# A change to a kernel

A Trainium2 kernel in raw Bass. Each change is traced through the code before it is run; then its result is given, and at the end why.

## The inputs

From the reference program:

~~~python
D_MODEL = 1024
BATCH = 1
SEQ = 256
DEPTH = 1
CHUNK = 64
EPS = 1e-6
A_HEADS = 16
A_HEAD_DIM = 64
A_WIDTH = A_HEADS * A_HEAD_DIM
LEFT_CHUNKS = 8
BAND = (LEFT_CHUNKS + 1) * CHUNK
REL_CLIP = 128
SSM_INNER = 2 * D_MODEL
SSM_HEAD_DIM = 64
SSM_HEADS = SSM_INNER // SSM_HEAD_DIM
SSM_GROUPS = 4
SSM_HPG = SSM_HEADS // SSM_GROUPS
SSM_STATE = 128
CONV_WIDTH = 4
CONV_CH = SSM_INNER + 2 * SSM_GROUPS * SSM_STATE
DT_MIN = 0.001
DT_MAX = 0.1
MEM_LEN = 256
X_HEADS = 4
X_HEAD_DIM = 256
X_WIDTH = X_HEADS * X_HEAD_DIM
N_BRANCH = 3
IN_SPLITS = (
    A_WIDTH,
    2 * A_WIDTH,
    3 * A_WIDTH,
    3 * A_WIDTH + SSM_INNER,
    3 * A_WIDTH + SSM_INNER + CONV_CH,
    3 * A_WIDTH + SSM_INNER + CONV_CH + SSM_HEADS,
    3 * A_WIDTH + SSM_INNER + CONV_CH + SSM_HEADS + X_WIDTH,
)
IN_COLS = 3 * A_WIDTH + SSM_INNER + CONV_CH + SSM_HEADS + X_WIDTH + N_BRANCH * D_MODEL
N_EXPERTS = 32
TOP_K = 4
D_EXPERT = D_MODEL
SWIGLU_LIMIT = 7.0
SWIGLU_ALPHA = 1.702
~~~

The reference program's inputs, by name, type and shape:

~~~text
x: float32 [1, 256, 1024]
mem: float32 [1, 256, 1024]
norm_mix: float32 [1, 1024]
w_in: float32 [1, 1024, 12320]
a_q_gain: float32 [1, 64]
a_k_gain: float32 [1, 64]
a_rel_bias: float32 [1, 16, 257]
conv_w: float32 [1, 4, 3072]
conv_b: float32 [1, 3072]
dt_bias: float32 [1, 32]
a_log: float32 [1, 32]
d_skip: float32 [1, 32]
ssm_norm: float32 [1, 2048]
norm_mem: float32 [1, 1024]
w_mem_kv: float32 [1, 1024, 2048]
x_q_gain: float32 [1, 256]
x_k_gain: float32 [1, 256]
w_br_a: float32 [1, 1024, 1024]
w_br_b: float32 [1, 2048, 1024]
w_br_c: float32 [1, 1024, 1024]
w_out: float32 [1, 1024, 1024]
norm_ffn: float32 [1, 1024]
w_router: float32 [1, 1024, 32]
b_router: float32 [1, 32]
w_gate: float32 [1, 32, 1024, 1024]
b_gate: float32 [1, 32, 1024]
w_up: float32 [1, 32, 1024, 1024]
b_up: float32 [1, 32, 1024]
w_down: float32 [1, 32, 1024, 1024]
b_down: float32 [1, 32, 1024]
~~~

## The kernel

This version passes the check below. Parts that the changes do not touch are left out, as marked.

~~~python
from contextlib import ExitStack
import concourse.bass as bass
from concourse import mybir
P = 128
F32 = mybir.dt.float32
F32R = mybir.dt.float32r
BF16 = mybir.dt.bfloat16
I32 = mybir.dt.int32
U32 = mybir.dt.uint32
ALU = mybir.AluOpType
ACT = mybir.ActivationFunctionType
AX = mybir.AxisListType.X
EPS = 1e-6
D = 1024
T = 256
TT = T // P
KC = D // P
NB = 512
A_HEADS, A_DIM = 16, 64
X_HEADS, X_DIM = 4, 256
MEM = 256
CHUNK = 64
REL_CLIP = 128
INNER = 2048
GROUPS, STATE, SSM_HEADS, SSM_DIM = 4, 128, 32, 64
GW = INNER // GROUPS
CONV_CH = INNER + 2 * GROUPS * STATE
CONV_T = CONV_CH // P
TAPS = 4
EXPERTS, TOP_K = 32, 4
BLK = 64
PASSES = T // BLK
LIMIT, ALPHA = 7.0, 1.702
MASKED = -1e30
LEAST = -87.0
RSQRT_SEED = 1597463007.0
SKEW = T + P
# ... lines 38 to 42 left out
BLOCKS = ([("xbc", 0), ("xbc", 1), ("q", 0), ("xbc", 2), ("xbc", 3), ("q", 1), ("xbc", 4), ("xbc", 5)]
# ... lines 44 to 49 left out
BLOCK_AT = {b: n for n, b in enumerate(BLOCKS)}
QUARTERS = 4
UNITS = QUARTERS * len(BLOCKS)
HALVES = 3
SPLITS = 4
GATES = ("gb", "ga", "gc")
def block_groups():
    out = []
    for name, i in BLOCKS:
        if name == "bb":
            if i % 2 == 1:
                out += [(name, i // 2, h) for h in range(2)]
        else:
            out += [(name, i, h) for h in range(2)]
    return out
GEMM = block_groups()
GEMM_AT = {g: n for n, g in enumerate(GEMM)}
def first(name, i=0):
    return QUARTERS * BLOCK_AT[(name, i)]
def block_end(name, i):
    return first(name, 2 * i + 1 if name == "bb" else i) + QUARTERS
def schedule():
    extra = [[] for _ in range(UNITS + 2)]
    def at(w, *step):
        extra[w].append(step)
# ... lines 75 to 115 left out
        w, of = k0 + 3 * u, (u, u // TT, u % TT)
# ... lines 117 to 129 left out
    def norm_of_heads(name, squares, sums, root, scale=()):
        for t in range(TT):
            at(squares[t], "square", name, t)
            at(sums[t], "headsum", name, t)
        at(root, "headnorm", name)
        for t, w in enumerate(scale):
            at(w, "headscale", name, t)
# ... lines 137 to 154 left out
    for slot in range(X_HEADS + 2):
# ... lines 156 to 169 left out
    for turn in range(5):
# ... lines 171 to 182 left out
N_UNITS = GROUPS * TT
POOL_UNITS = [w for w in range(QUARTERS - 1, UNITS, QUARTERS)
              if not first("z", 0) <= w < block_end("v", 1) and w < first("ba", 0)]
SCHED = schedule()
MISC_GROUPS = {"memT": 1, "hT": 1, "headT": 2, "scores2": 2, "probsT2": 2, "values2": 1, "scores": 1, "probsT": 1, "values": 1, "xsT": 1, "dtT": 1, "dt": 1, "cs": 1, "cb": 1,
               "yT": 2, "mergedT": 2, "outT": 2}
def misc_index():
    at, n = {}, 0
    for step in SCHED:
        at[step] = n
        n += MISC_GROUPS.get(step[0], 0)
        if step[0] == "ssm":
            n += 1 + step[3]
    at["tail"] = n
    at["places"] = n + TT
    at["end"] = n + 2 * TT
    return at
MISC_AT = misc_index()
def values_end(m):
    return MISC_AT[("values", m, m - A_HEADS)] + 1
def ssm_end(u):
    return MISC_AT[("ssm", u, u // TT, u % TT)] + 1 + u % TT
def hybrid_block_kernel(nc, x, mem, g_mix, w_in, w_dt, a_gains, rel_rev, conv_w, conv_b, dt_bias, a_log, d_skip,
                        g_ssm, g_mem, w_mem_kv, x_gains, w_br_a, w_br_b, w_br_c, w_out, norm_ffn, w_router,
                        b_router, w_gate, b_gate, w_up, b_up, w_down, b_down, bias_dram, out):
    with ExitStack() as ctx:
        def sb(name, shape, dt=F32):
            return ctx.enter_context(nc.sbuf_tensor(name, shape, dt))
        sems = {}
        def sem(name):
            if name not in sems:
                sems[name] = ctx.enter_context(nc.semaphore(name))
            return sems[name]
        REGION = 2048
        N_REGIONS = 14
        PART = 2 * NB
        WEIGHTS_END = N_REGIONS * REGION + HALVES * REGION + SPLITS * 2 * PART
        LOWER = 3 * D // 2
        ARENA = WEIGHTS_END + LOWER + P - SSM_HEADS
        base = (nc.sbuf_base + 31) // 32 * 32
        sb("arena", [P, ARENA + 8])
        def placed(name, shape, dt, offset):
            return nc.alloc_sbuf_tensor_at(name, shape, dt, offset=base + 4 * offset)
        S = placed("regions", [P, N_REGIONS + 7, REGION], F32, 0)
        SR = placed("regions_r", [P, N_REGIONS, REGION], F32R, 0)
        halves = placed("halves", [P, HALVES, 4, NB], F32, N_REGIONS * REGION)
        splits = placed("splits", [P, SPLITS, 2, 2, NB], F32R, (N_REGIONS + HALVES) * REGION)
        def by_token(i):
            return S[:, i].rearrange("p (t d) -> p t d", t=TT)
        def by_channel(i):
            return S[:, i].rearrange("p (c t) -> p c t", c=KC)
        def split_pair(hi, lo):
            return [SR[:, r].rearrange("p (c t) -> p c t", c=KC) for r in (hi, lo)]
# ... lines 236 to 268 left out
        after = sb("after", [P, P])
# ... lines 270 to 308 left out
        over = stat[:, 64:68]
# ... lines 310 to 335 left out
        TURNED = {"yT": (ybT, gssm_sb), "memT": (memT, gmem_sb), "hT": (hT, gain1_sb)}
        NORMS = {"q": (q_raw, A_HEADS, rs_q, 0), "k": (k_raw, A_HEADS, ss_h, 1), "kx": (kx_raw, X_HEADS, ss_h, 2),
# ... lines 338 to 351 left out
        NPAD = PASSES * EXPERTS + 1
# ... lines 353 to 357 left out
        ps = ctx.enter_context(nc.psum_tensor("ps", [P, 8, NB], F32))
        GEMM_BANKS, EXP_BANK, MISC_BANKS = (0, 1, 2, 3), 7, (4, 5, 6)
        ACC, D_BANK = (0, 1, 2, 3), 7
        X_BANK = MISC_BANKS[MISC_AT["places"] % 3]
        G_BANK, U_BANK = (bank for bank in MISC_BANKS if bank != X_BANK)
        gemm_taken = sem("gemm_taken")
        gain2_landed = sem("gain2_landed")
        misc_ready, misc_taken = sem("misc_ready"), sem("misc_taken")
        exp_ready, exp_taken = sem("exp_ready"), sem("exp_taken")
        landed = [sem(f"half_landed{k}") for k in range(HALVES)]
        bias_landed = [sem(f"bias_landed{k}") for k in range(4)]
        hi_ready, lo_ready, lo_ready_pool = sem("rounded"), sem("rest_by_vector"), sem("rest_by_pool")
        unit_used = sem("quarter_used")
        SLOTS, LOADS = 5, 3
        MATRICES = EXPERTS * LOADS
        ROUND, ROUNDS = 5, 5
        AHEAD, TURNS = 4, ROUND * LOADS // SLOTS
        HALVED = MATRICES - 2 * LOADS
        FIRST_PIECES = (3, 3, 4, 4, 4)
        e_landed = [sem(f"expert_landed{k}") for k in range(SLOTS)]
        e_done = [sem("gate_done"), sem("up_done"), sem("down_done")]
        LAST_PIECES = [((0, 4), (4, 8))] * 4 + [((0, 4), (4, 6), (6, 7), (7, 8)), ((0, 4), (4, 6), (6, 8))]
        piece_landed = [[sem(f"last_landed{k}{n}") for n in range(len(LAST_PIECES[k]))] for k in range(2 * LOADS)]
        again_landed = [sem(f"again_landed{k}") for k in range(LOADS)]
        def landings(slot, turn):
            return 16 * (FIRST_PIECES[slot] + 2 * min(turn, 2) + max(turn - 2, 0))
        MISC_END = MISC_AT["end"]
        COUNT_BANK = EXP_BANK
        GEMM_END = len(GEMM)
        def pool_rests(n):
            return sum(w < n for w in POOL_UNITS)
        def quarter(w):
            m = w // 2
            return halves[:, m % HALVES, 2 * (w % 2):2 * (w % 2) + 2], splits[:, w % SPLITS, 0], splits[:, w % SPLITS, 1]
        def weight_src(name, i):
            def rows(w, c0):
                return w.rearrange("(c p) n -> p c n", p=P)[:, :, c0:c0 + NB]
            if name in ("mk", "mv"):
                return rows(w_mem_kv, (0 if name == "mk" else D) + i * NB)
            if name in ("bc", "ba", "wo"):
                return rows({"bc": w_br_c, "ba": w_br_a, "wo": w_out}[name], i * NB)
            if name == "bb":
                return w_br_b[(i % 2) * D:(i % 2 + 1) * D].rearrange("(c p) n -> p c n", p=P)[
                    :, :, (i // 2) * NB:(i // 2 + 1) * NB]
            c0 = {"q": Q0, "k": K0, "v": V0, "z": Z0, "xbc": XBC0, "qx": QX0,
                  "ga": GATE0, "gb": GATE0 + D, "gc": GATE0 + 2 * D}[name]
            return rows(w_in, c0 + i * NB)
        def interleaved(v):
            return v.rearrange("q (p c) -> q c p", c=4)
        def expert_src(k, e):
            return (w_gate, w_up, w_down)[k][e].rearrange("(p c) n -> p c n", p=P)
        def hidden_of(v, h):
            return v.rearrange("p (m g q) -> p g m q", g=2, q=4)[:, h]
        def bias_of(h):
            return bass.AP(tensor=bias_dram.tensor, offset=h * SKEW, ap=[[1, P], [1, T]])
        def backwards(v):
            (lanes, rows), (step, n) = v.ap
            return bass.AP(tensor=v.tensor, offset=v.offset + step * (n - 1), ap=[[lanes, rows], [-step, n]])
        block = ctx.enter_context(nc.Block())
        @block.sync
        def _(sp):
            def load(m):
                name, i = BLOCKS[m // 2]
                if m >= HALVES:
                    done = 2 * (m - HALVES) + 2
                    sp.wait_ge(lo_ready, done - pool_rests(done))
                    if pool_rests(done):
                        sp.wait_ge(lo_ready_pool, pool_rests(done))
                sp.dma_start(halves[:, m % HALVES], weight_src(name, i)[:, 4 * (m % 2):4 * (m % 2) + 4])\
                    .then_inc(landed[m % HALVES], 16)
            def matrix_load(m, c0=0, c1=KC, signal=None):
                slot, chunks = m % SLOTS, slice(c0, c1)
                sp.dma_start(eslots[slot][:, chunks], expert_src(m % LOADS, m // LOADS)[:, chunks])\
                    .then_inc(signal or e_landed[slot], 16)
            def bias_loads():
                for n, rows in enumerate((b_gate, b_up, b_down)):
                    sp.dma_start(bias_raw[:, 256 * n:256 * (n + 1)], rows.rearrange("e (q c) -> (e q) c", q=4))\
                        .then_inc(sem("bias_landed_raw"), 16)
            def place_bias():
                sp.wait_ge(sem("bias_split"), 5)
                for r in range(3):
                    for q in range(4):
                        sp.dma_start(bias_parts[EXPERTS * r:EXPERTS * (r + 1), :, 256 * q:256 * (q + 1)],
                                     bias_cuts[r][q:P:4].rearrange("e (n c) -> e n c", n=3)).then_inc(sem("bias_placed"), 16)
            sp.dma_start(x_in[:, 0], x[0, 0:P]).then_inc(sem("x_landed0"), 16)
            sp.dma_start(gain1_rows, g_mix.rearrange("(c p) -> c p", p=P)).then_inc(sem("gain_landed"), 16)
            for m in range(2 * len(BLOCKS)):
                if m == 2 * BLOCK_AT[("xbc", 3)]:
                    sp.wait_ge(sem("rel_reversed"), 2)
# ... lines 447 to 458 left out
                if m == 2 * BLOCK_AT[("gc", 1)]:
                    sp.wait_ge(misc_ready, values_end(A_HEADS + X_HEADS - 1))
                    matrix_load(0, 0, 2)
                    matrix_load(4, 6, 8)
                if m == 2 * BLOCK_AT[("bc", 1)]:
                    sp.wait_ge(unit_used, first("ba", 1) + 4)
                    matrix_load(1, 2, 6)
                if m == 2 * BLOCK_AT[("wo", 0)]:
                    place_bias()
# ... lines 468 to 470 left out
                if m == 2 * BLOCK_AT[("ba", 1)]:
                    sp.wait_ge(unit_used, first("mv", 1) + 4)
                    matrix_load(2, 0, 2)
                    matrix_load(1, 6, 8)
                if m == 2 * BLOCK_AT[("ba", 1)] + 1:
                    sp.wait_ge(misc_ready, MISC_AT[("headT", "qx", 1)] + 2)
                    matrix_load(0, 2, 6)
            sp.wait_ge(unit_used, first("bc", 1) + 4)
            matrix_load(0, 6, 8)
            matrix_load(1, 0, 2)
            for done, c0 in ((UNITS - 4, 4), (UNITS - 2, 6), (UNITS, 2)):
                sp.wait_ge(lo_ready, done - pool_rests(done))
                sp.wait_ge(lo_ready_pool, pool_rests(done))
                matrix_load(2, c0, c0 + 2)
            for q in range(QUARTERS):
                sp.wait_ge(unit_used, UNITS - 3 + q)
                matrix_load(3, 2 * q, 2 * q + 2)
            matrix_load(4, 0, 2)
            sp.wait_ge(sem("logits_ready"), TT)
            matrix_load(4, 2, 4)
            sp.wait_ge(sem("h2_ready"), 2 * TT)
            sp.wait_ge(sem("x_opened"), 2 * TT)
            matrix_load(4, 4, 6)
            for m in range(SLOTS, 3 * SLOTS):
                freed = m - SLOTS
                sp.wait_ge(sem("half_done"), freed + 1)
                matrix_load(m, 0, 4)
                sp.wait_ge(e_done[freed % LOADS], freed // LOADS + 1)
                matrix_load(m, 4, 8)
            def round_loads(j, n0, n1):
                for n in range(n0, n1):
                    m, freed = 3 * SLOTS + n, 2 * SLOTS + n
                    sp.wait_ge(e_done[freed % LOADS], j * ROUND + freed // LOADS + 1)
                    sp.dma_start(eslots[m % SLOTS], expert_src(m % LOADS, j * ROUND + m // LOADS))\
                        .then_inc(e_landed[m % SLOTS], 16)
            with sp.Fori(0, ROUNDS) as j:
                round_loads(j, 0, ROUND * LOADS)
            for k in range(2 * LOADS):
                m = HALVED + k
                sp.wait_ge(e_done[(m - SLOTS) % LOADS], (m - SLOTS) // LOADS + 1)
                for n, (c0, c1) in enumerate(LAST_PIECES[k]):
                    matrix_load(m, c0, c1, piece_landed[k][n])
            sp.wait_ge(sem("passes_known"), 1)
            n_pass = sp.value_load(npass_i[0:1, 0:1], min_val=1, max_val=PASSES)
            with sp.If(n_pass > 1):
                with sp.Fori(1, n_pass) as b:
                    with sp.Fori(0, EXPERTS) as e:
                        for k in range(LOADS):
                            sp.wait_ge(sem("down_done"), b * EXPERTS + e)
                            sp.dma_start(eslots[k], expert_src(k, e)).then_inc(again_landed[k], 16)
            for t in range(TT):
# ... lines 522 to 525 left out
        def _(pool):
# ... lines 527 to 553 left out
            pool.dma_start(wr_sb[:], w_router.rearrange("(c p) n -> p c n", p=P)).then_inc(small, 16)
            for j, row in enumerate((dt_bias, a_log, d_skip, b_router)):
                pool.dma_start(head_rows[:, j], row.partition_broadcast(P)).then_inc(small, 16)
            pool.dma_start(gain2_sb[:], norm_ffn.rearrange("(c p) -> p c", p=P),
                           allow_slow_non_contiguous=True).then_inc(gain2_landed, 16)
            pool.dma_start(gain2_rows[:], norm_ffn.rearrange("(p c) -> p c", p=P)).then_inc(gain2_landed, 16)
            for step in SCHED:
                kind = step[0]
                if kind == "rest" and step[1] in POOL_UNITS:
                    w = step[1]
                    raw, hi, lo = quarter(w)
# ... lines 565 to 569 left out
        def _(act):
            roots = [0]
            def root(width):
                roots[0] += 1
                act.wait_ge(sem("variance"), roots[0])
                act.activation(root_out[:, 0:width], root_in[:, 0:width], ACT.Sqrt).then_inc(sem("root_ready"), 1)
            def exp_group(i):
                act.wait_ge(exp_ready, i + 1)
            def load_bias(h):
                act.dma_start(bias4[:, h % 4], bias_of(h)).then_inc(bias_landed[h % 4], 16)
# ... lines 580 to 591 left out
            for step in SCHED:
# ... lines 593 to 601 left out
                elif kind in TURNED:
                    pair, gain = TURNED[kind]
                    if step[1] == 0 and kind == "hT":
                        act.wait_ge(sem("gain_ready"), 1)
                    elif step[1] == 0:
# ... lines 607 to 614 left out
                elif kind == "mergedT":
                    for k in range(MISC_GROUPS[kind]):
# ... lines 617 to 619 left out
                        act.activation(mergedT[0][:, 2 * c2:2 * c2 + 2],
                                       ps[:, MISC_BANKS[n_misc % 3], :].rearrange("p (c t) -> p c t", c=2), ACT.Copy)\
                            .then_inc(sem(kind + "_rounded"), 1)
                elif kind == "take" and step[1] == "wo":
                    i = step[2]
                    cols = slice(i * NB, (i + 1) * NB)
                    for h in range(2):
                        act.wait_ge(gemm_taken, GEMM_AT[("wo", i, h)] + 1)
                        act.wait_ge(sem("br_merged"), 12)
                        act.activation(tmp[:, h], x_sb[:, h, cols], ACT.Square, accum_out=ss_part[:, 2 * i + h:2 * i + h + 1])\
                            .then_inc(sem("out_squares"), 1)
                elif kind == "take" and step[1:] != ("bc", 1):
                    name, i = step[1:]
                    cols = slice(i * NB, (i + 1) * NB)
# ... lines 634 to 785 left out
            n_pass = act.value_load(npass_i[0:1, 0:1], min_val=1, max_val=PASSES)
            def expert(i, ahead=True):
                act.wait_ge(sem("g_ready"), i + 1)
                act.activation(sg_sb, g_sb, ACT.Sigmoid, scale=ALPHA).then_inc(sem("sg_ready"), 1)
                act.wait_ge(sem("hot_wT_ready"), i + 1)
                act.activation(hot_wT, ps[:, D_BANK, 0:T].rearrange("p (t j) -> p t j", t=TT),
                               ACT.Copy).then_inc(sem("scatter_ready"), 1)
                if ahead:
                    act.wait_ge(sem("rows_gathered"), i + 1)
                    act.wait_ge(sem("gu_ready"), i + 1)
                    act.activation(rows_sb, ps[:, X_BANK, :], ACT.Copy).then_inc(sem("rows_copied"), 1)
                act.wait_ge(sem("actT_out"), i + 1)
                act.activation(actT.rearrange("p c j -> p (c j)"), ps[:, G_BANK, :], ACT.Copy)\
                    .then_inc(sem("actT_ready"), 1)
# ... lines 800 to 812 left out
        def _(dve):
            chain = [0]
            def link(ins):
                chain[0] += 1
                ins.then_inc(sem("vector_chain"), 1)
                dve.wait_ge(sem("vector_chain"), chain[0])
            misc = [0]
            roots = [0]
            def group():
                misc[0] += 1
                dve.wait_ge(misc_ready, misc[0])
                return MISC_BANKS[(misc[0] - 1) % 3]
            def variance(dst, src, width):
                roots[0] += 1
                dve.tensor_scalar(root_in[:, 0:dst.shape[1]], src, 1.0 / width, EPS, ALU.mult, ALU.add)\
                    .then_inc(sem("variance"), 1)
            def inverse_root(dst):
                n = dst.shape[1]
                v, r = root_in[:, 0:n], root_out[:, 0:n]
                dve.wait_ge(sem("root_ready"), roots[0])
                link(dve.reciprocal(dst, r))
                link(dve.tensor_tensor(r, dst, v, ALU.mult))
                link(dve.tensor_tensor(r, r, dst, ALU.mult))
                link(dve.tensor_scalar(r, r, -0.5, 1.5, ALU.mult, ALU.add))
                return dve.tensor_tensor(dst, dst, r, ALU.mult)
            def rstd(dst, src, width):
                variance(dst, src, width)
                link(inverse_root(dst))
# ... lines 841 to 869 left out
            for step in SCHED:
# ... lines 871 to 958 left out
                elif kind == "scores2":
                    p = step[1]
                    for j in range(2):
# ... lines 962 to 974 left out
                        for t, (lo, hi) in enumerate(((0, P), (P, 3 * P))):
                            chain[0] += 1
                            dve.tensor_reduce(mx[:, t:t + 1], sc[:, lo:hi], AX, ALU.max).then_inc(sem("vector_chain"), 1)
                        dve.wait_ge(sem("vector_chain"), chain[0])
                        dve.tensor_scalar(nmx[:, j], mx, -1.0, None, ALU.mult).then_inc(sem("maxima"), 1)
# ... lines 980 to 1001 left out
                elif kind == "scores":
# ... lines 1003 to 1007 left out
                    for t, (lo, hi) in enumerate(bounds):
                        dve.tensor_scalar(sc[:, lo:hi], ps[:, b, lo:hi], rs_qx[:, t * X_HEADS + h:t * X_HEADS + h + 1], None, ALU.mult)\
                            .then_inc(*((sem("vector_chain"), 1) if t == 0 else (misc_taken, 1)))
                    dve.wait_ge(sem("vector_chain"), chain[0])
                    dve.wait_ge(misc_taken, misc[0])
                    for t, (lo, hi) in enumerate(bounds):
                        chain[0] += 1
                        dve.tensor_reduce(mx[:, t:t + 1], sc[:, lo:hi], AX, ALU.max).then_inc(sem("vector_chain"), 1)
                    dve.wait_ge(sem("vector_chain"), chain[0])
                    dve.wait_ge(sem("exp_out"), 2 * m - 2)
# ... lines 1018 to 1098 left out
                elif kind == "dt":
# ... lines 1100 to 1105 left out
                    dve.scalar_tensor_tensor(out=dtw[:, 1], in0=dtw[:, 0], scalar=-1.0, in1=dtw[:, 0],
                                             op0=ALU.mult, op1=ALU.max).then_inc(sem("dt_abs"), 1)
                elif kind == "dt_log":
                    dve.wait_ge(sem("dt_exp"), 1)
# ... lines 1110 to 1112 left out
                elif kind == "dt_sum":
# ... lines 1114 to 1123 left out
                    link(dve.scalar_tensor_tensor(out=a_sb, in0=dt_sb, scalar=-1.0,
                                                  in1=a_head[:].unsqueeze(1).to_broadcast([P, TT, SSM_HEADS]),
                                                  op0=ALU.mult, op1=ALU.mult))
                    dve.tensor_scalar(a_sb, a_sb, LEAST, None, ALU.max).then_inc(sem("a_ready"), 1)
                    dve.wait_ge(sem("a_ready"), 1)
                    for t in range(TT):
# ... lines 1130 to 1193 left out
                elif kind == "bias":
# ... lines 1195 to 1198 left out
                    else:
                        dve.wait_ge(sem("bias_split"), turn)
                    if turn % 2 == 0:
                        ins = dve.tensor_copy(cut, bias_raw)
# ... lines 1203 to 1262 left out
            def add_out(t):
                n = GEMM_AT[("wo", 1, t)]
                if t == 0:
                    dve.wait_ge(sem("wo_first_tile"), 1)
                else:
                    dve.wait_ge(unit_used, UNITS)
                dve.tensor_tensor(x_sb[:, t, NB:2 * NB], x_sb[:, t, NB:2 * NB], ps[:, GEMM_BANKS[n % 4], :], ALU.add)\
                    .then_inc(gemm_taken, 1)
            def take_xT(t):
                b = group()
                dve.tensor_copy(xT[:, 4:8, t * P:(t + 1) * P], ps[:, b, :].rearrange("p (c t) -> p c t", c=4))\
                    .then_inc(misc_taken, 1)
            def left_to_scalar():
                misc[0] += 1
                dve.wait_ge(misc_taken, misc[0])
            def norm_begin(t):
                dve.wait_ge(sem("out_squares"), TT + t + 1)
                link(dve.tensor_tensor(ss_2[:, t:t + 1], ss_part[:, t:t + 1], ss_part[:, TT + t:TT + t + 1], ALU.add))
                variance(rs_2[:, t:t + 1], ss_2[:, t:t + 1], D)
# ... lines 1282 to 1297 left out
            def find_first(t):
                b = group()
                dve.wait_ge(sem("chosen_ready"), t + 1)
                dve.tensor_tensor(part[:, t], ps[:, b, 0:EXPERTS], chosen[:, t], ALU.mult).then_inc(misc_taken, 1)
                dve.wait_ge(misc_taken, misc[0])
                dve.tensor_scalar(hot[:, t], iota1[:], part[:, t, 0:1], None, ALU.is_equal)\
                    .then_inc(sem("hot_ready"), 1)
            def column(i):
                return slice(i, i + 1) if isinstance(i, int) else bass.ds(i, 1)
            def find(i):
                for t in range(TT):
                    dve.tensor_scalar(hot[:, t], iota_j[:], place4[:, t, column(i)], None, ALU.is_equal)\
                        .then_inc(sem("hot_ready"), 1)
            def take_gathered(n):
                dve.wait_ge(sem("gather_ready"), n)
                dve.tensor_tensor(xgT, ps[:, X_BANK, :].rearrange("p (c j) -> p c j", c=KC),
                                  gain2_rows[:].unsqueeze(2).to_broadcast([P, KC, BLK]), ALU.mult)\
                    .then_inc(sem("xg_ready"), 1)
            def take_turned(n):
                dve.wait_ge(sem("gather_ready"), n)
                dve.tensor_tensor(xgT.rearrange("p (h c) j -> p h c j", h=2),
                                  ps[:, X_BANK, :].rearrange("p (c h j) -> p h c j", c=4, h=2),
                                  gain2_rows[:].rearrange("p (h c) -> p h c", h=2).unsqueeze(3)
                                  .to_broadcast([P, 2, 4, BLK]), ALU.mult).then_inc(sem("xg_ready"), 1)
            def take_pick(i):
                dve.wait_ge(sem("picks_ready"), 3)
                dve.tensor_copy(pick[0:96], picks[0:96, column(i)].to_broadcast([96, BLK])).then_inc(sem("pick_ready"), 1)
# ... lines 1325 to 1336 left out
            dve.wait_ge(sem("counts_ready"), 1)
            dve.tensor_reduce(cmax, ps[:, COUNT_BANK, 0:EXPERTS], AX, ALU.max).then_inc(sem("counts_taken"), 1)
            dve.wait_ge(sem("counts_taken"), 1)
            link(dve.tensor_scalar(over, steps_b[:], cmax, None, ALU.is_lt))
# ... lines 1341 to 1363 left out
            n_pass = dve.value_load(npass_i[0:1, 0:1], min_val=1, max_val=PASSES)
            def expert(i, ahead=True, picked=False):
                if not picked:
                    take_pick(i)
                for t in range(TT):
                    dve.tensor_scalar(hot_w[:, t], iota2[:], place4[:, t, column(i)], weight4[:, t, column(i)],
                                      ALU.is_equal, ALU.mult).then_inc(sem("hot_w_ready"), 1)
                if ahead:
                    dve.wait_ge(sem("gather_ready"), i + 1)
                    find(i + 1)
                dve.wait_ge(sem("gate_done"), i + 1)
                dve.tensor_scalar(g_sb, ps[:, G_BANK, :], LIMIT, None, ALU.min).then_inc(sem("g_ready"), 1)
                dve.wait_ge(sem("sg_ready"), i + 1)
                dve.wait_ge(sem("g_ready"), i + 1)
                dve.tensor_tensor(gu_sb, g_sb, sg_sb, ALU.mult).then_inc(sem("gu_ready"), 1)
                dve.wait_ge(sem("up_done"), i + 1)
                dve.tensor_scalar(u_sb, ps[:, U_BANK, :], LIMIT, -LIMIT, ALU.min, ALU.max).then_inc(sem("u_ready"), 1)
                dve.wait_ge(sem("u_ready"), i + 1)
                dve.wait_ge(sem("gu_ready"), i + 1)
                dve.scalar_tensor_tensor(out=act_sb.rearrange("q (c p) -> q c p", c=4),
                                         in0=interleaved(u_sb), scalar=1.0, in1=interleaved(gu_sb),
                                         op0=ALU.add, op1=ALU.mult).then_inc(sem("act_ready"), 1)
                if ahead:
                    take_turned(i + 2)
                dve.wait_ge(sem("down_done"), i + 1)
                dve.tensor_copy(yb, ps[:, D_BANK, :]).then_inc(sem("yb_ready"), 1)
# ... lines 1390 to 1405 left out
        def _(pe):
            misc = [0]
            def group():
                n = misc[0]
                misc[0] += 1
                if n >= 3:
                    pe.wait_ge(misc_taken, n - 2)
                return MISC_BANKS[n % 3]
            def exp_bank(n):
                if n >= 1:
                    pe.wait_ge(exp_taken, n)
                return EXP_BANK
            def turn(dst, src):
                return pe.transpose(dst, src, ident[:])
            def by_columns(src, c2):
                b = group()
                for j in range(2):
                    for t in range(TT):
                        last = turn(ps[:, b, j * T + t * P:j * T + (t + 1) * P],
                                    src(t)[:, (2 * c2 + j) * P:(2 * c2 + j + 1) * P])
                last.then_inc(misc_ready, 1)
            def three_passes(out, lhs, rhs, start, stop):
                pe.matmul(out, lhs[0], rhs[0], start=start, stop=False, skip_group_check=True)
                pe.matmul(out, lhs[1], rhs[0], start=False, stop=False, skip_group_check=True)
                return pe.matmul(out, lhs[0], rhs[1], start=False, stop=stop, skip_group_check=True)
            def router(t, half):
                for c in range(4 * half, 4 * half + 4):
                    last = pe.matmul(ps[:, EXP_BANK, t * EXPERTS:(t + 1) * EXPERTS], xT[:, c, t * P:(t + 1) * P],
                                     wr_sb[:, c], start=(c == 0 and t == 0), stop=(c == KC - 1), skip_group_check=True)
                return last
# ... lines 1436 to 1439 left out
            for step in SCHED:
# ... lines 1441 to 1493 left out
                elif kind == "headT":
# ... lines 1495 to 1498 left out
                    else:
                        pe.wait_ge(sem("head_normed"), TT * (1 if name == "k" else 2))
                    for c2 in range(2 * part, 2 * part + 2):
                        by_columns(lambda t: raw[:, t], c2)
# ... lines 1503 to 1655 left out
            def second_tile(q):
                w = first("wo", 1) + q
                hi, lo = quarter(w)[1:]
                b = GEMM_BANKS[GEMM_AT[("wo", 1, 1)] % 4]
                for c in range(2):
                    k = 2 * q + c
                    last = three_passes(ps[:, b, :], (mergedT[0][:, k, P:T], mergedT[1][:, k, P:T]),
                                        (hi[:, c], lo[:, c]), k == 0, k == KC - 1)
                last.then_inc(unit_used, 1)
            def turn_out(t):
                b = group()
                pe.wait_ge(gemm_taken, GEMM_AT[("wo", 1, t)] + 1)
                for c in range(4):
                    last = turn(ps[:, b, c * P:(c + 1) * P], x_sb[:, t, (4 + c) * P:(5 + c) * P])
                last.then_inc(misc_ready, 1)
            def last_logits(t):
                pe.wait_ge(misc_taken, MISC_AT["tail"] + t + 1)
                router(t, 1).then_inc(sem("logits_ready"), 1)
            def gather(t0=0, t1=TT):
                for t in range(t0, t1):
                    for c in range(KC):
                        last = pe.matmul(ps[:, X_BANK, c * BLK:(c + 1) * BLK], h2[:, t, c * P:(c + 1) * P], hot[:, t],
                                         start=(t == 0 and c == 0), stop=(t == TT - 1), skip_group_check=True)
                if t1 == TT:
                    last.then_inc(sem("gather_ready"), 1)
            def gather_rows():
                for t in range(TT):
                    for h in range(2):
                        last = pe.matmul(ps[64 * h:64 * h + 64, X_BANK, :], hot[:, t], h2[:, t, h * NB:(h + 1) * NB],
                                         start=t == 0, stop=t == TT - 1, skip_group_check=True)
                last.then_inc(sem("rows_gathered"), 1)
            def turn_rows(i):
                pe.wait_ge(sem("rows_copied"), i)
                for c in range(4):
                    last = turn(ps[:, X_BANK, c * P:(c + 1) * P], rows_sb[:, c * P:(c + 1) * P])
                last.then_inc(sem("gather_ready"), 1)
            def open_sum(t, h):
                pe.matmul(ps[:, ACC[2 * t + h], :], ident[:], x_sb[:, t, h * NB:(h + 1) * NB], start=True, stop=False,
                          skip_group_check=True).then_inc(sem("x_opened"), 1)
            second_tile(0)
# ... lines 1696 to 1714 left out
            b = group()
            pe.matmul(ps[:, b, 0:EXPERTS], ones_r[:], chosen_r[:, 0], start=True, stop=False, skip_group_check=True)
            pe.wait_ge(sem("hot_ready"), 1)
            pe.wait_ge(sem("h2_ready"), 2)
# ... lines 1719 to 1721 left out
            pe.wait_ge(sem("chosen_ready"), 2)
            pe.matmul(ps[:, b, 0:EXPERTS], upto_r[:], chosen_r[:, 1], start=False, stop=True, skip_group_check=True)\
                .then_inc(misc_ready, 1)
            pe.wait_ge(sem("logits_taken"), TT)
# ... lines 1726 to 1731 left out
            open_sum(1, 1)
            def scatter(n, signal=None):
                pe.wait_ge(sem("yb_ready"), n + 1)
                for t in range(TT):
                    for h in range(2):
                        rows = slice(64 * h, 64 * h + 64)
                        last = pe.matmul(ps[:, ACC[2 * t + h], :], hot_wT[rows, t], yb[rows], start=False, stop=False,
                                         skip_group_check=True)
                        if signal is not None:
                            last.then_inc(signal, 1)
            pe.wait_ge(sem("hot_wT_zero"), 1)
            pe.wait_ge(misc_taken, MISC_END)
            pe.wait_ge(sem("counts_taken"), 1)
            pe.wait_ge(sem("bias_placed"), 16 * 12)
            pe.wait_ge(sem("logits_taken"), TT)
            pe.wait_ge(sem("passes_known"), 1)
            n_pass = pe.value_load(npass_i[0:1, 0:1], min_val=1, max_val=PASSES)
            def gate_or_up(i, k, pieces, halves_done=False):
                bank = (G_BANK, U_BANK)[k]
                for slot, c0, c1, landed_at, count in pieces:
                    pe.wait_ge(landed_at, count)
                    for c in range(c0, c1):
                        for h in range(2):
                            last = pe.matmul(ps[64 * h:64 * h + 64, bank, :].rearrange("j (m q) -> j m q", q=4),
                                             xgT[:, c], hidden_of(eslots[slot][:, c], h),
                                             start=c == 0, stop=c == KC - 1, skip_group_check=True)
                        if c == KC // 2 - 1:
                            if halves_done:
                                last.then_inc(sem("half_done"), 1)
                            pe.wait_ge(sem("pick_ready"), i + 1)
                            for h in range(2):
                                pe.matmul(ps[64 * h:64 * h + 64, bank, :].rearrange("j (m q) -> j m q", q=4),
                                          pick[0:96], hidden_of(bias_parts[0:96, k], h),
                                          start=False, stop=False, skip_group_check=True)
                last.then_inc(e_done[k], 1)
            def turn_places(i):
                pe.wait_ge(sem("hot_w_ready"), i * TT + TT)
                for t in range(TT):
                    last = turn(ps[:, D_BANK, t * P:(t + 1) * P], hot_w[:, t].rearrange("p r j -> p (r j)"))
                last.then_inc(sem("hot_wT_ready"), 1)
            def turn_activation(i):
                pe.wait_ge(sem("act_ready"), i + 1)
                for c in range(4):
                    last = turn(ps[:, G_BANK, c * P:(c + 1) * P], act_sb[:, c * P:(c + 1) * P])
                last.then_inc(sem("actT_out"), 1)
            def down(i, pieces, halves_done=False):
                pe.wait_ge(sem("actT_ready"), i + 1)
                pe.wait_ge(sem("scatter_ready"), i + 1)
                for h in range(2):
                    pe.matmul(ps[64 * h:64 * h + 64, D_BANK, :], pick[0:96], bias_parts[0:96, 2, h * NB:(h + 1) * NB],
                              start=True, stop=False, skip_group_check=True)
                for slot, c0, c1, landed_at, count in pieces:
                    pe.wait_ge(landed_at, count)
                    for c in range(c0, c1):
                        for h in range(2):
                            last = pe.matmul(ps[64 * h:64 * h + 64, D_BANK, :], actT[:, c % 4, 64 * (c // 4):64 * (c // 4) + 64],
                                             eslots[slot][:, c, h * NB:(h + 1) * NB],
                                             start=False, stop=c == KC - 1, skip_group_check=True)
                        if halves_done and c == KC // 2 - 1:
                            last.then_inc(sem("half_done"), 1)
                last.then_inc(e_done[2], 1)
            def keep_warm(n):
                for c in range(n):
                    pe.matmul(ps[:, X_BANK, c % KC * BLK:(c % KC + 1) * BLK], h2[:, 0, c % KC * P:(c % KC + 1) * P],
                              hot[:, 0], start=True, stop=True, skip_group_check=True)
            def expert(i, loads, ahead=True, halves_done=(False, False, False)):
                pe.wait_ge(sem("xg_ready"), i + 1)
                gate_or_up(i, 0, loads[0], halves_done[0])
                scatter(i)
                turn_places(i)
                gate_or_up(i, 1, loads[1], halves_done[1])
                if ahead:
                    pe.wait_ge(sem("hot_ready"), i * TT + 2 * TT)
                    gather_rows()
                    turn_activation(i)
                    turn_rows(i + 1)
                else:
                    keep_warm(KC)
                    turn_activation(i)
                    keep_warm(KC // 2)
                down(i, loads[2], halves_done[2])
            def whole(m, j=0):
                slot, turn = m % SLOTS, m // SLOTS
                return [(slot, 0, KC, e_landed[slot], landings(slot, turn) + 16 * TURNS * j)]
            for e in range(AHEAD):
                expert(e, [whole(LOADS * e + k) for k in range(LOADS)],
                       halves_done=[LOADS * e + k < 2 * SLOTS for k in range(LOADS)])
            with pe.Fori(0, ROUNDS) as j:
                for r in range(ROUND):
                    e = AHEAD + r
                    expert(j * ROUND + e, [whole(LOADS * e + k, j) for k in range(LOADS)])
            for e in range(AHEAD + ROUNDS * ROUND, HALVED // LOADS):
                expert(e, [whole(LOADS * e + k) for k in range(LOADS)])
            def in_pieces(k):
                return [((HALVED + k) % SLOTS, c0, c1, piece_landed[k][n], 16) for n, (c0, c1) in enumerate(LAST_PIECES[k])]
            for e in range(HALVED // LOADS, EXPERTS):
                expert(e, [in_pieces(LOADS * e + k - HALVED) for k in range(LOADS)], ahead=e < EXPERTS - 1)
            with pe.If(n_pass > 1):
                with pe.Fori(1, n_pass) as b:
                    with pe.Fori(0, EXPERTS) as e:
                        i = b * EXPERTS + e
                        pe.wait_ge(sem("hot_ready"), i * TT + TT)
                        gather()
                        expert(i, [[(k, 0, KC, again_landed[k], ((b - 1) * EXPERTS + e + 1) * 16)] for k in range(LOADS)],
                               ahead=False)
            scatter(n_pass * EXPERTS, sem("sums_ready"))
def kernel(**inputs):
    import numpy as np
    import concourse.bacc as bacc
    from concourse.bass_utils import run_bass_kernel_spmd
    src = {k: np.asarray(v) for k, v in inputs.items()}
    one = {k: v[0] for k, v in src.items() if k not in ("x", "mem")}
    def columns(v):
        return np.ascontiguousarray(v.reshape(-1, P).T)
# ... lines 1846 to 1858 left out
    }
    nc = bacc.Bacc("TRN2", target_bir_lowering=False, num_devices=1)
    arrays, aps = {}, []
    for name, a in args.items():
        a = np.ascontiguousarray(a)
        arrays["in_" + name] = a
        aps.append(nc.dram_tensor("in_" + name, a.shape, mybir.dt.from_np(a.dtype), kind="ExternalInput").ap())
    aps.append(nc.dram_tensor("bias_rows", (A_HEADS, P * (SKEW + 1)), F32).ap())
    aps.append(nc.dram_tensor("out_0", (1, T, D), F32, kind="ExternalOutput").ap())
# ... lines 1868 to 1871 left out
~~~

## The check

Each version is built for the chip and then run in the instruction-level simulator with its race detector on. The run must end, and the outputs must be finite and agree with the reference within bounds. A version can fail by a data race, a semaphore race, a deadlock, NaN or inf, wrong values, a read of memory that it has not written, or a refusal by the build. The simulator fills memory that was never written with NaN and refuses most reads of bytes that still belong to an earlier tile.

## Change 1, to the kernel above

~~~diff
--- before.py
+++ after.py
@@ -372,15 +372,17 @@
         MATRICES = EXPERTS * LOADS
         ROUND, ROUNDS = 5, 5
         AHEAD, TURNS = 4, ROUND * LOADS // SLOTS
-        HALVED = MATRICES - 2 * LOADS
-        FIRST_PIECES = (3, 3, 4, 4, 4)
+        LATE = MATRICES - 3 * LOADS
+        FIRST_PIECES, SECOND_PIECES = (3, 3, 4, 4, 4), (4, 2, 2, 2, 2)
         e_landed = [sem(f"expert_landed{k}") for k in range(SLOTS)]
         e_done = [sem("gate_done"), sem("up_done"), sem("down_done")]
-        LAST_PIECES = [((0, 4), (4, 8))] * 4 + [((0, 4), (4, 6), (6, 7), (7, 8)), ((0, 4), (4, 6), (6, 8))]
-        piece_landed = [[sem(f"last_landed{k}{n}") for n in range(len(LAST_PIECES[k]))] for k in range(2 * LOADS)]
+        HALVES_OF = ((0, 4), (4, 8))
+        LAST_PIECES = [HALVES_OF] * 6 + [((0, 4), (4, 6), (6, 8)), ((0, 2), (2, 4), (4, 6), (6, 7), (7, 8)),
+                                         ((0, 4), (4, 6), (6, 8))]
+        piece_landed = [[sem(f"last_landed{k}{n}") for n in range(len(LAST_PIECES[k]))] for k in range(3 * LOADS)]
         again_landed = [sem(f"again_landed{k}") for k in range(LOADS)]
         def landings(slot, turn):
-            return 16 * (FIRST_PIECES[slot] + 2 * min(turn, 2) + max(turn - 2, 0))
+            return 16 * (FIRST_PIECES[slot] + (turn > 0) * SECOND_PIECES[slot] + 2 * (turn > 1) + max(turn - 2, 0))
         MISC_END = MISC_AT["end"]
         COUNT_BANK = EXP_BANK
         GEMM_END = len(GEMM)
@@ -491,9 +493,14 @@
             sp.wait_ge(sem("h2_ready"), 2 * TT)
             sp.wait_ge(sem("x_opened"), 2 * TT)
             matrix_load(4, 4, 6)
-            for m in range(SLOTS, 3 * SLOTS):
+            for n in range(3):
+                sp.wait_ge(sem("quarter_done"), n + 1)
+                matrix_load(SLOTS, 2 * n, 2 * n + 2)
+            sp.wait_ge(e_done[0], 1)
+            matrix_load(SLOTS, 6, 8)
+            for m in range(SLOTS + 1, 3 * SLOTS):
                 freed = m - SLOTS
-                sp.wait_ge(sem("half_done"), freed + 1)
+                sp.wait_ge(sem("half_done"), freed)
                 matrix_load(m, 0, 4)
                 sp.wait_ge(e_done[freed % LOADS], freed // LOADS + 1)
                 matrix_load(m, 4, 8)
@@ -503,10 +510,11 @@
                     sp.wait_ge(e_done[freed % LOADS], j * ROUND + freed // LOADS + 1)
                     sp.dma_start(eslots[m % SLOTS], expert_src(m % LOADS, j * ROUND + m // LOADS))\
                         .then_inc(e_landed[m % SLOTS], 16)
-            with sp.Fori(0, ROUNDS) as j:
+            with sp.Fori(0, ROUNDS - 1) as j:
                 round_loads(j, 0, ROUND * LOADS)
-            for k in range(2 * LOADS):
-                m = HALVED + k
+            round_loads(ROUNDS - 1, 0, LATE - 3 * SLOTS - (ROUNDS - 1) * ROUND * LOADS)
+            for k in range(3 * LOADS):
+                m = LATE + k
                 sp.wait_ge(e_done[(m - SLOTS) % LOADS], (m - SLOTS) // LOADS + 1)
                 for n, (c0, c1) in enumerate(LAST_PIECES[k]):
                     matrix_load(m, c0, c1, piece_landed[k][n])
@@ -1746,7 +1754,7 @@
             pe.wait_ge(sem("logits_taken"), TT)
             pe.wait_ge(sem("passes_known"), 1)
             n_pass = pe.value_load(npass_i[0:1, 0:1], min_val=1, max_val=PASSES)
-            def gate_or_up(i, k, pieces, halves_done=False):
+            def gate_or_up(i, k, pieces, parts_done=0):
                 bank = (G_BANK, U_BANK)[k]
                 for slot, c0, c1, landed_at, count in pieces:
                     pe.wait_ge(landed_at, count)
@@ -1755,8 +1763,10 @@
                             last = pe.matmul(ps[64 * h:64 * h + 64, bank, :].rearrange("j (m q) -> j m q", q=4),
                                              xgT[:, c], hidden_of(eslots[slot][:, c], h),
                                              start=c == 0, stop=c == KC - 1, skip_group_check=True)
+                        if parts_done == 4 and c % 2 == 1 and c < KC - 1:
+                            last.then_inc(sem("quarter_done"), 1)
                         if c == KC // 2 - 1:
-                            if halves_done:
+                            if parts_done == 2:
                                 last.then_inc(sem("half_done"), 1)
                             pe.wait_ge(sem("pick_ready"), i + 1)
                             for h in range(2):
@@ -1774,7 +1784,7 @@
                 for c in range(4):
                     last = turn(ps[:, G_BANK, c * P:(c + 1) * P], act_sb[:, c * P:(c + 1) * P])
                 last.then_inc(sem("actT_out"), 1)
-            def down(i, pieces, halves_done=False):
+            def down(i, pieces, parts_done=0):
                 pe.wait_ge(sem("actT_ready"), i + 1)
                 pe.wait_ge(sem("scatter_ready"), i + 1)
                 for h in range(2):
@@ -1787,19 +1797,20 @@
                             last = pe.matmul(ps[64 * h:64 * h + 64, D_BANK, :], actT[:, c % 4, 64 * (c // 4):64 * (c // 4) + 64],
                                              eslots[slot][:, c, h * NB:(h + 1) * NB],
                                              start=False, stop=c == KC - 1, skip_group_check=True)
-                        if halves_done and c == KC // 2 - 1:
+                        if parts_done == 2 and c == KC // 2 - 1:
                             last.then_inc(sem("half_done"), 1)
                 last.then_inc(e_done[2], 1)
             def keep_warm(n):
                 for c in range(n):
                     pe.matmul(ps[:, X_BANK, c % KC * BLK:(c % KC + 1) * BLK], h2[:, 0, c % KC * P:(c % KC + 1) * P],
                               hot[:, 0], start=True, stop=True, skip_group_check=True)
-            def expert(i, loads, ahead=True, halves_done=(False, False, False)):
+            def expert(i, loads, ahead=True, parts_done=(0, 0, 0), opening=False):
                 pe.wait_ge(sem("xg_ready"), i + 1)
-                gate_or_up(i, 0, loads[0], halves_done[0])
-                scatter(i)
+                gate_or_up(i, 0, loads[0], parts_done[0])
+                if not opening:
+                    scatter(i)
                 turn_places(i)
-                gate_or_up(i, 1, loads[1], halves_done[1])
+                gate_or_up(i, 1, loads[1], parts_done[1])
                 if ahead:
                     pe.wait_ge(sem("hot_ready"), i * TT + 2 * TT)
                     gather_rows()
@@ -1809,23 +1820,21 @@
                     keep_warm(KC)
                     turn_activation(i)
                     keep_warm(KC // 2)
-                down(i, loads[2], halves_done[2])
+                down(i, loads[2], parts_done[2])
             def whole(m, j=0):
                 slot, turn = m % SLOTS, m // SLOTS
                 return [(slot, 0, KC, e_landed[slot], landings(slot, turn) + 16 * TURNS * j)]
             for e in range(AHEAD):
                 expert(e, [whole(LOADS * e + k) for k in range(LOADS)],
-                       halves_done=[LOADS * e + k < 2 * SLOTS for k in range(LOADS)])
+                       parts_done=[4 if e + k == 0 else 2 * (LOADS * e + k < 2 * SLOTS) for k in range(LOADS)], opening=e == 0)
             with pe.Fori(0, ROUNDS) as j:
                 for r in range(ROUND):
                     e = AHEAD + r
                     expert(j * ROUND + e, [whole(LOADS * e + k, j) for k in range(LOADS)])
-            for e in range(AHEAD + ROUNDS * ROUND, HALVED // LOADS):
-                expert(e, [whole(LOADS * e + k) for k in range(LOADS)])
             def in_pieces(k):
-                return [((HALVED + k) % SLOTS, c0, c1, piece_landed[k][n], 16) for n, (c0, c1) in enumerate(LAST_PIECES[k])]
-            for e in range(HALVED // LOADS, EXPERTS):
-                expert(e, [in_pieces(LOADS * e + k - HALVED) for k in range(LOADS)], ahead=e < EXPERTS - 1)
+                return [((LATE + k) % SLOTS, c0, c1, piece_landed[k][n], 16) for n, (c0, c1) in enumerate(LAST_PIECES[k])]
+            for e in range(LATE // LOADS, EXPERTS):
+                expert(e, [in_pieces(LOADS * e + k - LATE) for k in range(LOADS)], ahead=e < EXPERTS - 1)
             with pe.If(n_pass > 1):
                 with pe.Fori(1, n_pass) as b:
                     with pe.Fori(0, EXPERTS) as e:
~~~

### Trace

**Step 1. The diff, hunk by hunk.**
- Constants: `HALVED` (90) becomes `LATE = MATRICES - 3 * LOADS` = 96 - 9 = 87. `SECOND_PIECES`, nine `LAST_PIECES` lists and nine rows of `piece_landed` appear, and `landings` gets a new formula.
- SP, early loads: matrix 5 goes into slot 0 in quarters, paced by the new semaphore `quarter_done`. Matrices 6 to 14 wait `half_done >= freed`.
- SP, rounds: the `Fori` makes four trips, then a static `round_loads(4, 0, 12)` follows, then nine matrices in pieces.
- PE, `gate_or_up` and `down`: `halves_done` becomes `parts_done`, where 4 means quarter signals and 2 means a half signal.
- PE, `expert`: `opening` skips `scatter(0)`, which used `yb`, `hot_wT`, the `ACC` banks and a wait on `yb_ready`.
- PE, the loops: expert 0 is marked, the single `whole` expert 29 after the loop goes, and experts 29 to 31 use pieces.

**Step 2. Do PE's quarter signals match the reads of slot 0?** For e = 0, k = 0, `parts_done` is 4, and `c % 2 == 1 and c < KC - 1` holds at c = 1, 3, 5. That gives three increments, each on the h = 1 matmul of its chunk. The Trainium skill's TensorE page says matmuls start and complete in program order, so increment n+1 follows every read of chunks up to 2n+1. SP then loads `2 * n, 2 * n + 2`: chunks 0-1 after 1, 2-3 after 2, 4-5 after 3. Chunks 6-7 follow `e_done[0] >= 1`, set on the c = 7 matmul. At c = 3 the half test is `parts_done == 2`, false here, so that matmul carries one increment only. Write-after-read on slot 0 is ordered in all four quarters.

**Step 3. Does `half_done` still count correctly without matrix 0?** The list is `4 if e + k == 0 else 2 * (LOADS * e + k < 2 * SLOTS)`. Matrices 1 to 9 get 2, and 10 and 11 get 0. PE runs the matrices in number order, so the nth increment belongs to matrix n. SP waits `half_done >= freed`: m = 6 waits 1 for matrix 1; m = 10 waits 5; m = 14 waits 9, the last increment. Each such load writes chunks 0-3, and the second half waits for `e_done[freed % LOADS] >= freed // LOADS + 1`. For m = 10, freed = 5, this is `down_done >= 2`, the down of expert 1. The counts agree.

**Step 4. Do the landing totals agree with the DMAs?** First turn: slot 0 gets (0,2), (2,6), (6,8), three; slot 1 gets (2,6), (6,8), (0,2), three; slot 2 gets (0,2) and three more, four; slot 3 four; slot 4 gets (6,8), (0,2), (2,4), (4,6), four. Second turn: slot 0 has four quarters and the others two halves, matching `(4, 2, 2, 2, 2)`. Third turn: two each. Later turns: one each.
Matrix 5 waits 16 * (3 + 4) = 112; matrix 10 waits 144; matrix 15 waits 160. In the PE loop, m = 12 (slot 2, turn 2) waits 16 * 8 = 128 plus 48j. At j = 1 the actual matrix is 27, slot 2, turn 5, after three more loads: 176. These agree.
Could a partial count from several DMAs in flight meet a wait? Every wait asks for the whole total issued to that slot so far, and loads of the next turn are held until PE has passed that wait. For slot 0, turn 1 starts only after `quarter_done >= 1`, which PE reaches after its wait for 48. No mixing remains.

**Step 5. Do SP's rounds cover each matrix once?** Trips j = 0 to 3 load actual matrices 15 to 74. The static call's bound is 87 - 15 - 60 = 12, so n = 0..11, matrices 75 to 86. At n = 0, m = 15: `expert_src(0, 4 * 5 + 5)`, expert 25, gate, which is matrix 75. At n = 11, m = 26: expert 28, down, matrix 86, slot 1; freed = 21, so the wait is `gate_done >= 20 + 7 + 1` = 28, matrix 81, which is slot 1's occupant. `j` is a plain integer here, and every use of it is arithmetic or an index.
The pieces then begin at m = 87, slot 2, freed 82: `up_done >= 28`. The last, m = 95, slot 0, frees 90: `gate_done >= 31`. No gap and no overlap.

**Step 6. Does PE consume the same division?** The loop runs experts 4 to 28, matrices 12 to 86. `range(LATE // LOADS, EXPERTS)` is 29, 30, 31, and the piece index `LOADS * e + k - LATE` runs 0 to 8. The removed loop covered expert 29 only, now in the first piece rows. Row 7 is (0,2), (2,4), (4,6), (6,7), (7,8): chunks in order and complete. Rows 6 and 8 are complete too. Each piece has its own semaphore, filled once with 16 and awaited at 16. Expert 31 alone has `ahead` false, as before.

**Step 7. Can the new load order deadlock?** The gate of expert 0 needs slot 0 only, loaded before the quarter loop. SP's waits for quarters 1 to 3 and for `gate_done` need only that gate and its `pick_ready`. The next wait, `half_done >= 1`, needs the up matrix in slot 1, loaded long before. In the tail, m needs m - 5 finished, and m - 5 was loaded earlier on the same SP stream. No cycle appears.

**Step 8. What did `scatter(0)` guard?** It waited `yb_ready >= 1` and added into `ACC`. The remaining waits are `n + 1`, so `scatter(1)` wants 2: the unseen opening increment plus expert 0's copy. Expert 1's copy cannot arrive early, because its `down` follows `scatter(1)` on PE.
Is D_BANK safe for `turn_places(0)`? Bank 7's earlier readers are covered by `counts_taken` and `logits_taken`, both awaited before the experts. For i >= 1, `scatter(i)` still comes first and covers the `yb` copy out of bank 7.
`hot_wT` is rewritten by ACT after `hot_wT_ready`; PE waits `hot_wT_zero` beforehand, so that overwrite stays ordered. `ACC` was opened by `open_sum` with `start=True`, so `scatter(1)` accumulates with bits set.

**Step 9. Is the zeroing of `yb` still ordered against expert 0's `tensor_copy(yb, ...)`?** Formerly PE's wait of 1 joined them. The zeroing lines are left out, so the engine is unknown. If VectorE does it, its own wait on `g_ready` before the copy, raised by a later VectorE instruction, orders the writes; if another engine does, a join through other semaphores is needed. No printed line shows a fault.

**Step 10. Were the sums changed in value?** `hot_wT` is zeroed, as `hot_wT_zero` indicates, so the removed matmuls added zero to `ACC`. The final `scatter(n_pass * EXPERTS, ...)` still adds the last expert. With more passes, `expert` defaults to `opening=False`.

**Step 11. Does the semaphore count fit?** `piece_landed` rises from 15 to 23 and `quarter_done` adds one, nine more in all. The Trainium skill gives 256 per NeuronCore; the full total cannot be formed from the printed lines. No buffer grows.

**Step 12. Weighing.** The counts, slots and last pieces all resolve. The riskiest new access is the quarter overwrite of slot 0 during gate 0, closed by `last.then_inc(sem("quarter_done"), 1)` on PE's in-order matmuls. Residual doubt lies in the unseen initial `yb` write and the semaphore total. The forecast is a pass.

Verdict before the run: it passes the check (chance of passing: 83 in 100).

### Result

The version passed the check. It also gave the right result on a Trainium2 chip.

## Why change 1 passed

A near version failed with a data race:

~~~text
RaceCondition: Single-core race (core 0)
WRITE(regions_49) without proper synchronization with prior op WRITE(regions_49) that updates expert_landed2 to 368, but this WRITE only waited on expert_landed2 >= 352. Both are SDMA packets (numbered per (queue, engine) ring, over the whole run, in the order their producers registered them): prior is packets on HWDGE queue of SP (qSPDynamicHW) engines 0,1,2,3,4,5,6,7,8,9,10,11,12,13,14,15 (#212 on engine 0); current is packets on HWDGE queue of SP (qSPDynamicHW) engines 0,1,2,3,4,5,6,7,8,9,10,11,12,13,14,15 (#215 on engine 0): same ring (engine 0), but no packet from #212 up to (not includin [cut]
[cut]
~~~

From that version to this one:

~~~diff
--- before.py
+++ after.py
@@ -511,6 +511,7 @@
                     sp.dma_start(eslots[m % SLOTS], expert_src(m % LOADS, j * ROUND + m // LOADS))\
                         .then_inc(e_landed[m % SLOTS], 16)
-            with sp.Fori(0, ROUNDS) as j:
+            with sp.Fori(0, ROUNDS - 1) as j:
                 round_loads(j, 0, ROUND * LOADS)
+            round_loads(ROUNDS - 1, 0, LATE - 3 * SLOTS - (ROUNDS - 1) * ROUND * LOADS)
             for k in range(3 * LOADS):
                 m = LATE + k
~~~

The change moves the start of the piecewise tail from matrix 90 to 87, so SP must stop its whole loads at 86. Otherwise one matrix reaches the same slot by two DMAs that nothing orders. The printed version runs `sp.Fori(0, ROUNDS - 1)`, which loads matrices 15 to 74, and then `round_loads(ROUNDS - 1, 0, LATE - 3 * SLOTS - (ROUNDS - 1) * ROUND * LOADS)`, which loads 12 more, 75 to 86. The pieces begin at 87.

The near version kept five full trips and so also loaded 87, 88 and 89 whole. By `landings`, slot 2 stands at 16 * 22 = 352 once matrix 82 has landed and at 368 once a whole load of 87 has landed. The message names exactly that pair: a prior write that brings `expert_landed2` to 368, and a write with only 352 behind it, the first piece of 87. Both wait for the same `up_done >= 28`, which frees slot 2 from matrix 82, and neither waits for the other.

The rule is from the skill's DMA page: DMAs on the same queue that write the same bytes are not ordered by it, and a wait on the completion semaphore orders them. The old code was safe because five trips ended at 89 and its pieces began at `HALVED`, 90.

The trace in hindsight. The forecast was right. Step 5 decided it: it counted the static call as 12 loads ending at matrix 86 and set the first piece at 87, "No gap and no overlap". Step 6 showed that PE divides the matrices at the same point. The pass in the simulator settles two doubts for the checker: the unseen first write of `yb` in step 9 and the semaphore total in step 11. Step 8's opening increment of `yb_ready`, step 9's engine and step 10's zeroed `hot_wT` rested on left-out lines.

To carry over. When a change moves the matrix at which whole loads give way to piecewise loads, recount the last index that the loop writes and the first that the tail writes, on both the loading and the consuming engine. A shared wait for a free slot does not order two loads into it.
